# A change to a kernel

A Trainium2 kernel in Tile. Each change is traced through the code before it is run; then its result is given, and at the end why.

## The inputs

From the reference program:

~~~python
D_MODEL = 1024
BATCH = 1
SEQ = 1024
DEPTH = 1
CHUNK = 64
Q_BLOCK = 128
ATT_WIDTH = D_MODEL // 2
N_DIFF_HEADS = 4
DIFF_HEAD_DIM = ATT_WIDTH // (2 * N_DIFF_HEADS)
GMLP_WIDTH = D_MODEL - ATT_WIDTH
N_GMLP_GROUPS = 4
GMLP_GROUP_DIM = GMLP_WIDTH // N_GMLP_GROUPS
GMLP_CHUNK = 128
IN_WIDTH = 3 * ATT_WIDTH + 2 * GMLP_WIDTH
D_FF = 2816
CONV_WIDTH = 3
ROPE_THETA = 10000.0
LN_EPS = 1e-5
DEEPNORM_ALPHA = (2 * DEPTH) ** 0.25
DEEPNORM_BETA = (8 * DEPTH) ** -0.25
kernel_name = "hybrid_diffattn_gmlp_convffn_deepnorm"
_first_inputs = setup_inputs
_narrow_inputs = setup_inputs
~~~

The reference program's inputs, by name, type and shape:

~~~text
x: float32 [1, 1024, 1024]
w_in: float32 [1, 1024, 2560]
lambda_q1: float32 [1, 64]
lambda_k1: float32 [1, 64]
lambda_q2: float32 [1, 64]
lambda_k2: float32 [1, 64]
subln_g: float32 [1, 128]
gmlp_ln_g: float32 [1, 512]
gmlp_ln_b: float32 [1, 512]
w_spatial: float32 [1, 4, 128, 128]
b_spatial: float32 [1, 4, 128]
w_out: float32 [1, 1024, 1024]
ln1_g: float32 [1, 1024]
ln1_b: float32 [1, 1024]
w_gate: float32 [1, 1024, 2816]
w_up: float32 [1, 1024, 2816]
conv_w: float32 [1, 3, 2816]
conv_b: float32 [1, 2816]
w_down: float32 [1, 2816, 1024]
ln2_g: float32 [1, 1024]
ln2_b: float32 [1, 1024]
~~~

## The kernel

This version passes the check below.

~~~python
import math
from contextlib import ExitStack
import concourse.bass as bass
import concourse.tile as tile
from concourse import mybir
from concourse.masks import make_identity
from concourse._compat import with_exitstack
F32 = mybir.dt.float32
F32R = mybir.dt.float32r
BF16 = mybir.dt.bfloat16
AF = mybir.ActivationFunctionType
ALU = mybir.AluOpType
AX = mybir.AxisListType
P = 128
S = 1024
D = 1024
DFF = 2816
NK = D // P
NT = S // P
NF = DFF // P
H = 4
DV = 128
ATT = 512
EPS = 1e-5
ALPHA = 2.0 ** 0.25
LAMBDA_INIT = 0.8 - 0.6 * math.exp(-0.3 * 0)
QSCALE = 0.125
NEG = -1.0e30
G = 2
@with_exitstack
def hybrid_layer_kernel(
    ctx: ExitStack,
    tc: tile.TileContext,
    xT: bass.AP,
    x: bass.AP,
    w_vz: bass.AP,
    w_qk: bass.AP,
    lams: bass.AP,
    subln_g: bass.AP,
    gln_g: bass.AP,
    gln_b: bass.AP,
    w_sT: bass.AP,
    b_sT: bass.AP,
    w_out: bass.AP,
    ln1_g: bass.AP,
    ln1_b: bass.AP,
    w_gate: bass.AP,
    w_up: bass.AP,
    conv_w: bass.AP,
    conv_b: bass.AP,
    w_down: bass.AP,
    ln2_g: bass.AP,
    ln2_b: bass.AP,
    cos_t: bass.AP,
    sin_t: bass.AP,
    out: bass.AP,
):
    nc = tc.nc
    V = nc.vector
    A = nc.scalar
    PE = nc.tensor
    GP = nc.gpsimd
    def release(pool):
        pool.release()
    const = ctx.enter_context(tc.tile_pool(name="const", bufs=1))
    ypool = ctx.enter_context(tc.tile_pool(name="ypool", bufs=8))
    xpool = ctx.enter_context(tc.tile_pool(name="xpool", bufs=20, side="right"))
    ps1p = ctx.enter_context(tc.tile_pool(name="ps1p", bufs=4, space=bass.MemoryType.PSUM))
    ps2p = ctx.enter_context(tc.tile_pool(name="ps2p", bufs=2, space=bass.MemoryType.PSUM))
    uid = [0]
    def nm(s):
        uid[0] += 1
        return f"{s}{uid[0]}"
    def ps1():
        return ps1p.tile([P, 512], F32, tag="ps1", name=nm("ps1_"))
    def ps2():
        return ps2p.tile([P, 2, 512], F32, tag="ps2", name=nm("ps2_"))
    def xslot(shape, name, dt=F32R):
        return xpool.tile(shape, dt, tag="xs", name=nm(name))
    def yslot(shape, name):
        return ypool.tile(shape, F32, tag="ys", name=nm(name))
    def bc_row(ap, n):
        return ap.rearrange("(o n) -> o n", o=1).broadcast_to([P, n])
    def split(hi, lo, src, lo_eng=None):
        A.activation(hi, src, AF.Copy)
        (lo_eng or V).tensor_tensor(lo, src, hi.bitcast(F32), op=ALU.subtract)
    def mm3(po, lhs, rhs, start, stop):
        (lh, ll), (rh, rl) = lhs, rhs
        PE.matmul(po, lhsT=lh, rhs=rh, start=start, stop=False)
        PE.matmul(po, lhsT=lh, rhs=rl, start=False, stop=False)
        PE.matmul(po, lhsT=ll, rhs=rh, start=False, stop=stop)
    ident = const.tile([P, P], F32, name="ident")
    ones = const.tile([P, P], F32, name="ones")
    mhalf = const.tile([P, 16], F32, name="mhalf")
    m_l = const.tile([P, P], BF16, name="m_l")
    m_r = const.tile([P, 64], BF16, name="m_r")
    lam4 = const.tile([P, 4, 64], F32, name="lam4")
    nlam = const.tile([P, 1], F32, name="nlam")
    sg = const.tile([P, 1], F32, name="sg")
    cw = const.tile([P, NF, 3], F32, name="cw")
    cb = const.tile([P, NF], F32, name="cb")
    zp = tc.alloc_tile_pool(name="zp", bufs=1)
    xt = []
    zw = {}
    def load_x(k):
        raw = zp.tile([P, S], F32, tag="xraw", name=nm("xraw"), bufs=3)
        t = (xslot([P, S], "xh"), xslot([P, S], "xl"))
        n = 2 if k == 0 else 1
        for j in range(n):
            c = slice(j * S // n, (j + 1) * S // n)
            A.dma_start(raw[:, c], xT[k * P : (k + 1) * P, c])
            split(t[0][:, c], t[1][:, c], raw[:, c])
        xt.append(t)
    def load_zw(c, k):
        raw = zp.tile([P, 512], F32, tag="zraw", name=nm("zraw"), bufs=3)
        nc.sync.dma_start(raw, w_vz[k * P : (k + 1) * P, c * 512 : (c + 1) * 512])
        t = zp.tile([P, 2, 512], F32R, tag="zw", name=nm("zw"), bufs=12)
        split(t[:, 0], t[:, 1], raw)
        zw[c, k] = (t[:, 0], t[:, 1])
    def xtok(k, t):
        return tuple(a[:, t * P : (t + 1) * P] for a in xt[k])
    for k in range(NK):
        load_zw(1, k)
        load_x(k)
        if k == 0:
            make_identity(nc, ident)
            V.memset(ones, 1.0)
            V.memset(mhalf, -0.5)
            GP.memset(m_l, 0.0)
            GP.memset(m_l[0:1, 0:64], 1.0)
            GP.memset(m_r, 0.0)
            GP.memset(m_r[0:1, :], NEG)
    glg = zp.tile([P, ATT], F32, name="glg")
    glb = zp.tile([P, ATT], F32, name="glb")
    wsr = zp.tile([P, H, P], F32, name="wsr")
    ws = zp.tile([P, 2, H, P], F32R, name="ws")
    bs = zp.tile([P, H], F32, name="bs")
    GP.dma_start(glg, bc_row(gln_g, ATT))
    GP.dma_start(glb, bc_row(gln_b, ATT))
    GP.dma_start(wsr, w_sT)
    GP.dma_start(bs, b_sT)
    GP.dma_start(lam4, lams.rearrange("(o a) b -> o a b", o=1).broadcast_to([P, 4, 64]))
    GP.dma_start(sg, subln_g)
    GP.dma_start(cw, conv_w)
    GP.dma_start(cb, conv_b)
    GP.affine_select(
        wsr, wsr, pattern=[[0, H], [1, P]], compare_op=ALU.is_ge, fill=0.0, base=0, channel_multiplier=-1
    )
    split(ws[:, 0], ws[:, 1], wsr)
    def proj_tok(c, evac):
        pts = [ps1() for _ in range(4)]
        for k in range(NK):
            for t in range(4):
                mm3(pts[t], xtok(k, t), zw[c, k], k == 0, k == NK - 1)
        for t in range(4):
            evac(t, pts[t])
        for t in range(4, NT, 2):
            pt = ps2()
            for j in range(2):
                for k in range(NK):
                    mm3(pt[:, j], xtok(k, t + j), zw[c, k], k == 0, k == NK - 1)
                evac(t + j, pt[:, j])
    ub = [yslot([P, 2, ATT], "ub") for _ in range(4)]
    def evac_u(t, pt):
        A.activation(ub[t // 2][:, t % 2, :], pt, AF.Gelu)
    proj_tok(1, evac_u)
    for k in range(NK):
        load_zw(2, k)
    vg = {}
    def evac_vg(t, pt):
        cs, tt = t // 4, t % 4
        g32 = zp.tile([P, H, P], F32, tag="g32", name=nm("g32"), bufs=3)
        A.activation(g32, pt.rearrange("p (g d) -> p g d", g=H), AF.Gelu)
        st = zp.tile([P, H, 6], F32, tag="st", name=nm("st"), bufs=2)
        mv = zp.tile([P, H, 2], F32, tag="mv", name=nm("mv"), bufs=2)
        rs = zp.tile([P, H], F32, tag="rs", name=nm("rs"), bufs=2)
        for g in range(H):
            V.bn_stats(st[:, g, :], g32[:, g, :])
        for g in range(H):
            V.bn_aggr(mv[:, g, :], st[:, g, :])
        V.tensor_scalar(rs, mv[:, :, 1], EPS, None, op0=ALU.add)
        GP.tensor_tensor(rs, rs, mhalf[:, 0:H], op=ALU.pow)
        for g in range(H):
            V.tensor_scalar(
                g32[:, g, :], g32[:, g, :], mv[:, g, 0:1], rs[:, g : g + 1], op0=ALU.subtract, op1=ALU.mult
            )
        gf = g32.rearrange("p g d -> p (g d)")
        V.tensor_tensor(gf, gf, glg, op=ALU.mult)
        V.tensor_tensor(gf, gf, glb, op=ALU.add)
        if tt == 0:
            for gp in range(2):
                vg[cs, gp] = (xslot([P, 4, 256], "vgh"), xslot([P, 4, 256], "vgl"))
        for gp in range(2):
            hi, lo = vg[cs, gp]
            split(hi[:, tt, :], lo[:, tt, :], gf[:, gp * 256 : (gp + 1) * 256])
        if tt == 3:
            gate(cs)
    def gate(cs):
        for g in range(H):
            pt = ps1()
            po = pt.rearrange("p (c d) -> p c d", c=4)
            rhs = tuple(a[:, :, (g % 2) * P : (g % 2 + 1) * P] for a in vg[cs, g // 2])
            mm3(po, (ws[:, 0, g, :], ws[:, 1, g, :]), rhs, True, True)
            for j in range(2):
                u = ub[cs * 2 + j][:, :, g * P : (g + 1) * P]
                V.scalar_tensor_tensor(
                    u, po[:, 2 * j : 2 * j + 2, :], bs[:, g : g + 1], u, op0=ALU.add, op1=ALU.mult
                )
    proj_tok(2, evac_vg)
    for k in range(NK):
        load_zw(0, k)
    vr = [yslot([P, 2, ATT], "vr") for _ in range(4)]
    def evac_v(t, pt):
        (A.copy if t % 2 else V.tensor_copy)(vr[t // 2][:, t % 2, :], pt)
    proj_tok(0, evac_v)
    release(zp)
    stk = tc.alloc_tile_pool(name="stk", bufs=11, reuse_waits="tile")
    qp = tc.alloc_tile_pool(name="qp", bufs=1, reuse_waits="tile")
    cos_s = qp.tile([P, S], F32, name="cos_s")
    sin_s = qp.tile([P, S], F32, name="sin_s")
    nc.sync.dma_start(cos_s, cos_t)
    nc.sync.dma_start(sin_s, sin_t)
    nstk = [0]
    def stack(name):
        nstk[0] += 1
        if nstk[0] <= 11:
            return stk.tile([P, S], F32R, tag="stk", name=nm(name))
        return xslot([P, S], name)
    stacks = []
    LOW, HIGH = slice(0, 64), slice(64, 128)
    def rope(pt, cols):
        t1 = qp.tile([P, 512], F32, tag="t1", name=nm("t1"), bufs=3)
        t2 = qp.tile([P, 512], F32, tag="t2", name=nm("t2"), bufs=3)
        V.tensor_tensor(t1, pt, cos_s[:, cols], op=ALU.mult)
        for b in range(0, P, 64):
            lo, hi = slice(b, b + 32), slice(b + 32, b + 64)
            V.tensor_tensor(t2[lo], pt[hi], sin_s[hi, cols], op=ALU.mult)
            V.tensor_tensor(t2[hi], pt[lo], sin_s[lo, cols], op=ALU.mult)
        GP.tensor_tensor(t1, t1, t2, op=ALU.add)
        return t1
    def sub(out_, a, b):
        V.tensor_tensor(out_, a, b.bitcast(F32), op=ALU.subtract)
    for h in range(H):
        wt = []
        for e in (h, H + h):
            raw = qp.tile([P, NK, P], F32, tag="qraw", name=nm("qraw"), bufs=2)
            nc.sync.dma_start(raw, w_qk[e])
            w = qp.tile([P, 2, NK, P], F32R, tag="qw", name=nm("qw"), bufs=2)
            split(w[:, 0], w[:, 1], raw)
            wt.append(w)
        q0, q1, k0, k1, kl = (stack(n) for n in ("qs0_", "qs1_", "kh0_", "kh1_", "kl"))
        stacks.append((q0, q1, k0, k1, kl))
        for sel in range(2):
            for half in range(2):
                cols = slice(half * 512, (half + 1) * 512)
                pt = ps1()
                for k in range(NK):
                    w = wt[sel]
                    mm3(pt, (w[:, 0, k], w[:, 1, k]), tuple(a[:, cols] for a in xt[k]), k == 0, k == NK - 1)
                r = rope(pt, cols)
                if sel == 0:
                    A.copy(q0[LOW, cols], r[LOW])
                    A.copy(q1[HIGH, cols], r[HIGH])
                    sub(q0[HIGH, cols], r[LOW], q0[LOW, cols])
                    sub(q1[LOW, cols], r[HIGH], q1[HIGH, cols])
                else:
                    A.copy(k0[LOW, cols], r[LOW])
                    A.copy(k1[HIGH, cols], r[HIGH])
                    A.copy(k0[HIGH, cols], r[LOW])
                    A.copy(k1[LOW, cols], r[HIGH])
                    sub(kl[LOW, cols], r[LOW], k0[LOW, cols])
                    sub(kl[HIGH, cols], r[HIGH], k1[HIGH, cols])
    release(qp)
    ap = tc.alloc_tile_pool(name="ap", bufs=1, reuse_waits="tile")
    lt = ap.tile([P, 64], F32, name="lt")
    ls = ap.tile([P, 2], F32, name="ls")
    for j in range(2):
        V.tensor_tensor(lt, lam4[:, 2 * j, :], lam4[:, 2 * j + 1, :], op=ALU.mult)
        V.tensor_reduce(ls[:, j : j + 1], lt, axis=AX.X, op=ALU.add)
    A.activation(ls, ls, AF.Exp)
    V.tensor_tensor(nlam, ls[:, 1:2], ls[:, 0:1], op=ALU.subtract)
    V.tensor_scalar(nlam, nlam, LAMBDA_INIT, None, op0=ALU.subtract)
    V.tensor_scalar(sg, sg, 1.0 - LAMBDA_INIT, None, op0=ALU.mult)
    oT = {}
    def softmax_block(h, qb, sm):
        q0, q1, k0, k1, kl = stacks[h]
        L = (qb + 1) * P
        nb = 1 if L <= 512 else 2
        n = L // nb
        nn = max(n, 256)
        qc = slice(qb * P, (qb + 1) * P)
        mx = ap.tile([P, 2], F32, tag="mx", name=nm("mx"), bufs=4)
        ps = []
        for j, (qs, kh, rows) in enumerate(((q0, k0, LOW), (q1, k1, HIGH))):
            sc = ps2()
            for b in range(nb):
                kc = slice(b * n, b * n + nn)
                last = b == nb - 1
                PE.matmul(sc[:, b, 0:nn], lhsT=qs[:, qc], rhs=kh[:, kc], start=True, stop=False)
                if last:
                    PE.matmul(sc[:, b, n - 64 : n], lhsT=m_l, rhs=m_r, start=False, stop=False)
                PE.matmul(sc[:, b, 0:nn], lhsT=qs[rows, qc], rhs=kl[rows, kc], start=False, stop=True)
            V.tensor_reduce(mx[:, j : j + 1], sc[:, 0:nb, 0:n], axis=AX.XY, op=ALU.max)
            V.tensor_scalar(mx[:, j : j + 1], mx[:, j : j + 1], -QSCALE, None, op0=ALU.mult)
            p = ap.tile([P, S], F32, tag=f"p{j}", name=nm(f"p{j}_"), bufs=2)
            A.activation(
                p[:, 0:L].rearrange("p (b n) -> p b n", b=nb),
                sc[:, 0:nb, 0:n],
                AF.Exp,
                bias=mx[:, j : j + 1],
                scale=QSCALE,
                accum_out=sm[:, j : j + 1],
            )
            ps.append(p)
        nr = ap.tile([P, 1], F32, tag="nr", name=nm("nr"), bufs=4)
        V.reciprocal(nr, sm[:, 1:2])
        V.tensor_scalar(nr, nr, sm[:, 0:1], nlam[:, 0:1], op0=ALU.mult, op1=ALU.mult)
        a = ps[0]
        V.scalar_tensor_tensor(a[:, 0:L], ps[1][:, 0:L], nr[:, 0:1], ps[0][:, 0:L], op0=ALU.mult, op1=ALU.add)
        return a
    def attend(h, i, a, sm, vh, vl):
        nkt = 2 * i + 2
        po = ps1()
        for kg in range(nkt // 2):
            hi = ap.tile([P, 2, 2, P], F32R, tag="ath", name=nm("ath"), bufs=5)
            lo = ap.tile([P, 2, 2, P], F32R, tag="atl", name=nm("atl"), bufs=5)
            pt = ps1().rearrange("p (k j q) -> p k j q", k=2, j=2)
            full = kg < i
            for kk in range(2):
                kt = 2 * kg + kk
                for j in range(2):
                    if full or j >= kk:
                        PE.transpose(pt[:, kk, j, :], a[j][:, kt * P : (kt + 1) * P], ident)
            if full:
                split(hi, lo, pt)
            else:
                split(hi[:, 0], lo[:, 0], pt[:, 0])
                split(hi[:, 1, 1], lo[:, 1, 1], pt[:, 1, 1])
                GP.memset(hi[:, 1, 0].bitcast(F32), 0.0)
                GP.memset(lo[:, 1, 0].bitcast(F32), 0.0)
            for kk in range(2):
                kt = 2 * kg + kk
                mm3(po[:, 0:256], (vh[:, kt, :], vl[:, kt, :]), (hi[:, kk], lo[:, kk]), kt == 0, kt == nkt - 1)
        o = ap.tile([P, 256], F32, tag="o", name=nm("o"), bufs=2)
        sq = ap.tile([P, 256], F32, tag="sq", name=nm("sq"), bufs=2)
        A.copy(o, po[:, 0:256])
        A.activation(sq, po[:, 0:256], AF.Square)
        pq = ps1()
        for j in range(2):
            PE.matmul(pq[:, j : j + 1], lhsT=sq[:, j * P : (j + 1) * P], rhs=ones[:, 0:1], start=True, stop=True)
        rs = ap.tile([P, 2], F32, tag="rs", name=nm("rs"), bufs=4)
        s0 = sm[:, :, 0]
        V.scalar_tensor_tensor(rs, s0, EPS, s0, op0=ALU.mult, op1=ALU.mult)
        V.scalar_tensor_tensor(rs, pq[:, 0:2], 1.0 / DV, rs, op0=ALU.mult, op1=ALU.add)
        GP.tensor_tensor(rs, rs, mhalf[:, 0:2], op=ALU.pow)
        dg = ap.tile([P, 2, P], F32, tag="dg", name=nm("dg"), bufs=2)
        for j in range(2):
            GP.tensor_scalar(dg[:, j, :], ident, rs[:, j : j + 1], None, op0=ALU.mult)
        pb = ps1()
        PE.matmul(pb[:, 0:256], lhsT=ones, rhs=dg.rearrange("p j q -> p (j q)"), start=True, stop=True)
        V.scalar_tensor_tensor(o, o, sg[:, 0:1], pb[:, 0:256], op0=ALU.mult, op1=ALU.mult)
        half = i // 2
        if i % 2 == 0:
            oT[h, half] = xslot([P, 2, 512], "oT")
        t = oT[h, half]
        c = slice((i % 2) * 256, (i % 2 + 1) * 256)
        split(t[:, 0, c], t[:, 1, c], o, lo_eng=GP)
    pend = None
    for h in range(H):
        vh, vl = xslot([P, NT, DV], "vh"), xslot([P, NT, DV], "vl")
        for j in range(4):
            split(
                vh[:, 2 * j : 2 * j + 2, :], vl[:, 2 * j : 2 * j + 2, :], vr[j][:, :, h * DV : (h + 1) * DV], lo_eng=GP
            )
        for i in range(4):
            sm = ap.tile([P, 2, 2], F32, tag="sm", name=nm("sm"), bufs=4)
            a = [softmax_block(h, 2 * i + j, sm[:, j, :]) for j in range(2)]
            if pend is not None:
                attend(*pend)
            pend = (h, i, a, sm, vh, vl)
    attend(*pend)
    release(ap)
    release(stk)
    op = tc.alloc_tile_pool(name="op", bufs=1, reuse_waits="tile")
    obT = {}
    for half in range(2):
        for g in range(H):
            t = op.tile([P, 2, 512], F32R, tag="obT", name=nm("obT"), bufs=8)
            pt = ps1()
            for c in range(4):
                cc = half * 4 + c
                PE.transpose(pt[:, c * P : (c + 1) * P], ub[cc // 2][:, cc % 2, g * P : (g + 1) * P], ident)
            split(t[:, 0], t[:, 1], pt)
            obT[g, half] = t
    def load_row(pool, ap_, name):
        t = pool.tile([P, D], F32, name=name)
        GP.dma_start(t, bc_row(ap_, D))
        return t
    g1 = load_row(op, ln1_g, "g1")
    b1 = load_row(op, ln1_b, "b1")
    x1 = []
    stats = []
    x1T = {}
    def lnorm(pool, r, st, o, g, b):
        mv = pool.tile([P, 2], F32, tag="mv", name=nm("mv"), bufs=3)
        V.bn_aggr(mv, st)
        rs = pool.tile([P, 1], F32, tag="rs", name=nm("rs"), bufs=3)
        V.tensor_scalar(rs, mv[:, 1:2], EPS, None, op0=ALU.add)
        GP.tensor_tensor(rs, rs, mhalf[:, 0:1], op=ALU.pow)
        for c in (slice(0, 512), slice(512, 1024)):
            V.tensor_scalar(o[:, c], r[:, c], mv[:, 0:1], rs[:, 0:1], op0=ALU.subtract, op1=ALU.mult)
            V.tensor_tensor(o[:, c], o[:, c], g[:, c], op=ALU.mult)
            V.tensor_tensor(o[:, c], o[:, c], b[:, c], op=ALU.add)
    for c in range(2):
        cols = slice(c * 512, (c + 1) * 512)
        wo = {}
        for e in (4, 5, 6, 7, 0, 1, 2, 3):
            raw = op.tile([P, 512], F32, tag="oraw", name=nm("oraw"), bufs=3)
            nc.sync.dma_start(raw, w_out[e * P : (e + 1) * P, cols])
            w = op.tile([P, 2, 512], F32R, tag="ow", name=nm("ow"), bufs=8)
            split(w[:, 0], w[:, 1], raw)
            wo[e] = (w[:, 0], w[:, 1])
        for t in range(NT):
            xn = op.tile([P, 512], F32, tag="xn", name=nm("xn"), bufs=3)
            A.dma_start(xn, x[t * P : (t + 1) * P, cols])
            pt = ps1()
            tk = slice((t % 4) * P, (t % 4 + 1) * P)
            for n, e in enumerate((4, 5, 6, 7, 0, 1, 2, 3)):
                src = oT[e, t // 4] if e < 4 else obT[e - 4, t // 4]
                mm3(pt, (src[:, 0, tk], src[:, 1, tk]), wo[e], n == 0, n == 7)
            if c == 0:
                x1.append(yslot([P, D], "x1"))
                stats.append(op.tile([P, 2, 6], F32, tag="stt", name=nm("stt"), bufs=8))
            V.scalar_tensor_tensor(x1[t][:, cols], xn, ALPHA, pt, op0=ALU.mult, op1=ALU.add)
            V.bn_stats(stats[t][:, c, :], x1[t][:, cols])
            if c == 0:
                continue
            lnorm(op, x1[t], stats[t], x1[t], g1, b1)
            half = t // 4
            if t % 4 == 0:
                for ep in range(4):
                    x1T[half, ep] = (xslot([P, 2, 512], "x1h"), xslot([P, 2, 512], "x1l"))
            for eg in range(2):
                pt = ps1().rearrange("p (e q) -> p e q", e=4)
                for e in range(4):
                    PE.transpose(pt[:, e, :], x1[t][:, (eg * 4 + e) * P : (eg * 4 + e + 1) * P], ident)
                for k in range(2):
                    hi, lo = x1T[half, eg * 2 + k]
                    split(hi[:, :, tk], lo[:, :, tk], pt[:, 2 * k : 2 * k + 2, :])
    release(op)
    fp = tc.alloc_tile_pool(name="fp", bufs=1, reuse_waits="tile")
    g2 = load_row(fp, ln2_g, "g2")
    b2 = load_row(fp, ln2_b, "b2")
    def load_gu(w, f):
        raw = fp.tile([P, NK, P], F32, tag="raw", name=nm("raw"), bufs=3)
        nc.sync.dma_start(raw, w[f])
        t = fp.tile([P, 2, NK, P], F32R, tag="gu", name=nm("gu"), bufs=3)
        split(t[:, 0], t[:, 1], raw)
        return t
    def up_gate(f):
        res = []
        for w in (w_gate, w_up):
            wt = load_gu(w, f)
            pt = ps2()
            for half in range(2):
                for k in range(NK):
                    rhs = tuple(a[:, k % 2, :] for a in x1T[half, k // 2])
                    mm3(pt[:, half], (wt[:, 0, k], wt[:, 1, k]), rhs, k == 0, k == NK - 1)
            res.append(pt.rearrange("p a b -> p (a b)"))
        pg, pu = res
        c = fp.tile([P, S], F32, tag="c", name=nm("c"), bufs=3)
        A.activation(c, pg, AF.Identity, scale=cw[:, f, 2:3], bias=cb[:, f : f + 1])
        V.scalar_tensor_tensor(c[:, 1:S], pg[:, 0 : S - 1], cw[:, f, 1:2], c[:, 1:S], op0=ALU.mult, op1=ALU.add)
        V.scalar_tensor_tensor(c[:, 2:S], pg[:, 0 : S - 2], cw[:, f, 0:1], c[:, 2:S], op0=ALU.mult, op1=ALU.add)
        A.activation(c, c, AF.Silu)
        V.tensor_tensor(c, c, pu, op=ALU.mult)
        yh, yl = xslot([P, S], "yh"), xslot([P, S], "yl")
        split(yh, yl, c)
        raw = fp.tile([P, D], F32, tag="raw", name=nm("raw"), bufs=3)
        nc.sync.dma_start(raw, w_down[f * P : (f + 1) * P, :])
        wd = fp.tile([P, 2, D], F32R, tag="wd", name=nm("wd"), bufs=3)
        split(wd[:, 0], wd[:, 1], raw)
        return (yh, yl), wd
    def down(first, grp, last):
        for t in range(NT):
            tk = slice(t * P, (t + 1) * P)
            st = None
            if last:
                st = fp.tile([P, 2, 6], F32, tag="st", name=nm("st"), bufs=3)
            for c in range(2):
                cols = slice(c * 512, (c + 1) * 512)
                pt = ps1()
                for n, ((yh, yl), wd) in enumerate(grp):
                    mm3(pt, (yh[:, tk], yl[:, tk]), (wd[:, 0, cols], wd[:, 1, cols]), n == 0, n == len(grp) - 1)
                acc = x1[t][:, cols]
                if first:
                    V.scalar_tensor_tensor(acc, acc, ALPHA, pt, op0=ALU.mult, op1=ALU.add)
                else:
                    V.tensor_tensor(acc, acc, pt, op=ALU.add)
                if last:
                    V.bn_stats(st[:, c, :], acc)
            if last:
                o = fp.tile([P, D], F32, tag="o", name=nm("o"), bufs=1)
                lnorm(fp, x1[t], st, o, g2, b2)
                nc.sync.dma_start(out[tk, :], o)
    pend = None
    cur = []
    for f in range(NF):
        cur.append(up_gate(f))
        if pend is not None:
            down(*pend)
            pend = None
        if len(cur) == G or f == NF - 1:
            pend = (f < G, cur, f == NF - 1)
            cur = []
    down(*pend)
    release(fp)
def kernel(**inputs):
    import numpy as np
    import concourse.bacc as _bacc
    from concourse.bass_utils import run_bass_kernel_spmd as _run
    def lay(a):
        return np.ascontiguousarray(a)
    v = {n: np.asarray(a) for n, a in inputs.items()}
    x = v["x"][0]
    w_in = v["w_in"][0]
    def tiles(w, n):
        return lay(w.reshape(NK, P, n, P).transpose(2, 1, 0, 3))
    half = 32
    e = np.arange(0, 64, 2, dtype=np.float32) / np.float32(64)
    inv = np.float32(1.0) / np.power(10000.0, e.astype(np.float64)).astype(np.float32)
    ang = (np.arange(S, dtype=np.float32)[None, :] * inv[:, None]).astype(np.float64)
    cos = np.cos(ang).astype(np.float32)
    sin = np.sin(ang).astype(np.float32)
    arrays = {
        "xT": lay(x.T),
        "x": lay(x),
        "w_vz": lay(w_in[:, 1024:]),
        "w_qk": tiles(w_in[:, :1024], 8),
        "lams": lay(np.concatenate([v["lambda_q1"], v["lambda_k1"], v["lambda_q2"], v["lambda_k2"]], axis=0)),
        "subln_g": lay(v["subln_g"][0].reshape(P, 1)),
        "gln_g": lay(v["gmlp_ln_g"][0]),
        "gln_b": lay(v["gmlp_ln_b"][0]),
        "w_sT": lay(v["w_spatial"][0].transpose(2, 0, 1)),
        "b_sT": lay(v["b_spatial"][0].T),
        "w_out": lay(v["w_out"][0]),
        "ln1_g": lay(v["ln1_g"][0]),
        "ln1_b": lay(v["ln1_b"][0]),
        "w_gate": tiles(v["w_gate"][0], NF),
        "w_up": tiles(v["w_up"][0], NF),
        "conv_w": lay(v["conv_w"][0].reshape(3, NF, P).transpose(2, 1, 0)),
        "conv_b": lay(v["conv_b"][0].reshape(NF, P).T),
        "w_down": lay(v["w_down"][0]),
        "ln2_g": lay(v["ln2_g"][0]),
        "ln2_b": lay(v["ln2_b"][0]),
        "cos_t": lay(np.concatenate([cos] * 4, axis=0)),
        "sin_t": lay(np.concatenate([sin, -sin] * 2, axis=0)),
    }
    nc = _bacc.Bacc("TRN2", target_bir_lowering=False, num_devices=1)
    args = [nc.dram_tensor(n, a.shape, F32, kind="ExternalInput").ap() for n, a in arrays.items()]
    args.append(nc.dram_tensor("out", (S, D), F32, kind="ExternalOutput").ap())
    with tile.TileContext(nc) as tc:
        hybrid_layer_kernel(tc, *args)
    r = _run(nc, [arrays], core_ids=[0])
    return np.asarray(r.results[0]["out"]).reshape(1, S, D)
~~~

## The check

Each version is built for the chip and then run in the instruction-level simulator with its race detector on. The run must end, and the outputs must be finite and agree with the reference within bounds. A version can fail by a data race, a semaphore race, a deadlock, NaN or inf, wrong values, a read of memory that it has not written, or a refusal by the build. The simulator fills memory that was never written with NaN and refuses most reads of bytes that still belong to an earlier tile. Tile gives a tile its slot at its first write; tiles of one tag take their slots in the order in which the code first writes them, while other ready work may be reordered; a deadlock over slots is found when the kernel is built.

## Change 1, to the kernel above

~~~diff
--- before.py
+++ after.py
@@ -27,6 +27,7 @@
 QSCALE = 0.125
 NEG = -1.0e30
 G = 2
+EV = ("AA", "AA")
 @with_exitstack
 def hybrid_layer_kernel(
     ctx: ExitStack,
@@ -65,16 +66,24 @@
     const = ctx.enter_context(tc.tile_pool(name="const", bufs=1))
     ypool = ctx.enter_context(tc.tile_pool(name="ypool", bufs=8))
     xpool = ctx.enter_context(tc.tile_pool(name="xpool", bufs=20, side="right"))
-    ps1p = ctx.enter_context(tc.tile_pool(name="ps1p", bufs=4, space=bass.MemoryType.PSUM))
-    ps2p = ctx.enter_context(tc.tile_pool(name="ps2p", bufs=2, space=bass.MemoryType.PSUM))
     uid = [0]
     def nm(s):
         uid[0] += 1
         return f"{s}{uid[0]}"
+    psum = []
+    def open_psum(n1, n2):
+        for p in reversed(psum):
+            p.release()
+        psum[:] = [
+            tc.alloc_tile_pool(
+                name=nm(f"psum{w}_"), bufs=b, space=bass.MemoryType.PSUM, reuse_waits="tile" if psum else "pool"
+            )
+            for w, b in ((1, n1), (2, n2))
+        ]
     def ps1():
-        return ps1p.tile([P, 512], F32, tag="ps1", name=nm("ps1_"))
+        return psum[0].tile([P, 512], F32, tag="ps1", name=nm("ps1_"))
     def ps2():
-        return ps2p.tile([P, 2, 512], F32, tag="ps2", name=nm("ps2_"))
+        return psum[1].tile([P, 2, 512], F32, tag="ps2", name=nm("ps2_"))
     def xslot(shape, name, dt=F32R):
         return xpool.tile(shape, dt, tag="xs", name=nm(name))
     def yslot(shape, name):
@@ -89,6 +98,7 @@
         PE.matmul(po, lhsT=lh, rhs=rh, start=start, stop=False)
         PE.matmul(po, lhsT=lh, rhs=rl, start=False, stop=False)
         PE.matmul(po, lhsT=ll, rhs=rh, start=False, stop=stop)
+    open_psum(4, 2)
     ident = const.tile([P, P], F32, name="ident")
     ones = const.tile([P, P], F32, name="ones")
     mhalf = const.tile([P, 16], F32, name="mhalf")
@@ -147,25 +157,26 @@
         wsr, wsr, pattern=[[0, H], [1, P]], compare_op=ALU.is_ge, fill=0.0, base=0, channel_multiplier=-1
     )
     split(ws[:, 0], ws[:, 1], wsr)
-    def proj_tok(c, evac):
-        pts = [ps1() for _ in range(4)]
-        for k in range(NK):
+    def proj_tok(c, evac, mid=None, nxt=None):
+        for base in (0, 4):
+            if base == 0:
+                pts = [ps1() for _ in range(4)]
+            else:
+                pp = [ps2() for _ in range(2)]
+                pts = [p[:, j] for p in pp for j in range(2)]
+            for k in range(NK):
+                if base and nxt is not None:
+                    load_zw(nxt, k)
+                for t in range(4):
+                    mm3(pts[t], xtok(k, base + t), zw[c, k], k == 0, k == NK - 1)
+            if base == 0 and mid is not None:
+                mid()
             for t in range(4):
-                mm3(pts[t], xtok(k, t), zw[c, k], k == 0, k == NK - 1)
-        for t in range(4):
-            evac(t, pts[t])
-        for t in range(4, NT, 2):
-            pt = ps2()
-            for j in range(2):
-                for k in range(NK):
-                    mm3(pt[:, j], xtok(k, t + j), zw[c, k], k == 0, k == NK - 1)
-                evac(t + j, pt[:, j])
+                evac(base + t, pts[t])
     ub = [yslot([P, 2, ATT], "ub") for _ in range(4)]
     def evac_u(t, pt):
         A.activation(ub[t // 2][:, t % 2, :], pt, AF.Gelu)
-    proj_tok(1, evac_u)
-    for k in range(NK):
-        load_zw(2, k)
+    proj_tok(1, evac_u, nxt=2)
     vg = {}
     def evac_vg(t, pt):
         cs, tt = t // 4, t % 4
@@ -193,8 +204,6 @@
         for gp in range(2):
             hi, lo = vg[cs, gp]
             split(hi[:, tt, :], lo[:, tt, :], gf[:, gp * 256 : (gp + 1) * 256])
-        if tt == 3:
-            gate(cs)
     def gate(cs):
         for g in range(H):
             pt = ps1()
@@ -206,13 +215,12 @@
                 V.scalar_tensor_tensor(
                     u, po[:, 2 * j : 2 * j + 2, :], bs[:, g : g + 1], u, op0=ALU.add, op1=ALU.mult
                 )
-    proj_tok(2, evac_vg)
-    for k in range(NK):
-        load_zw(0, k)
+    proj_tok(2, evac_vg, nxt=0)
+    gate(0)
     vr = [yslot([P, 2, ATT], "vr") for _ in range(4)]
     def evac_v(t, pt):
         (A.copy if t % 2 else V.tensor_copy)(vr[t // 2][:, t % 2, :], pt)
-    proj_tok(0, evac_v)
+    proj_tok(0, evac_v, mid=lambda: gate(1))
     release(zp)
     stk = tc.alloc_tile_pool(name="stk", bufs=11, reuse_waits="tile")
     qp = tc.alloc_tile_pool(name="qp", bufs=1, reuse_waits="tile")
@@ -238,8 +246,8 @@
             V.tensor_tensor(t2[hi], pt[lo], sin_s[lo, cols], op=ALU.mult)
         GP.tensor_tensor(t1, t1, t2, op=ALU.add)
         return t1
-    def sub(out_, a, b):
-        V.tensor_tensor(out_, a, b.bitcast(F32), op=ALU.subtract)
+    def sub(out_, a, b, scale=1.0):
+        V.scalar_tensor_tensor(out_, a, scale, b.bitcast(F32), op0=ALU.mult, op1=ALU.subtract)
     for h in range(H):
         wt = []
         for e in (h, H + h):
@@ -259,10 +267,10 @@
                     mm3(pt, (w[:, 0, k], w[:, 1, k]), tuple(a[:, cols] for a in xt[k]), k == 0, k == NK - 1)
                 r = rope(pt, cols)
                 if sel == 0:
-                    A.copy(q0[LOW, cols], r[LOW])
-                    A.copy(q1[HIGH, cols], r[HIGH])
-                    sub(q0[HIGH, cols], r[LOW], q0[LOW, cols])
-                    sub(q1[LOW, cols], r[HIGH], q1[HIGH, cols])
+                    A.activation(q0[LOW, cols], r[LOW], AF.Copy, scale=QSCALE)
+                    A.activation(q1[HIGH, cols], r[HIGH], AF.Copy, scale=QSCALE)
+                    sub(q0[HIGH, cols], r[LOW], q0[LOW, cols], QSCALE)
+                    sub(q1[LOW, cols], r[HIGH], q1[HIGH, cols], QSCALE)
                 else:
                     A.copy(k0[LOW, cols], r[LOW])
                     A.copy(k1[HIGH, cols], r[HIGH])
@@ -272,6 +280,7 @@
                     sub(kl[HIGH, cols], r[HIGH], k1[HIGH, cols])
     release(qp)
     ap = tc.alloc_tile_pool(name="ap", bufs=1, reuse_waits="tile")
+    open_psum(2, 3)
     lt = ap.tile([P, 64], F32, name="lt")
     ls = ap.tile([P, 2], F32, name="ls")
     for j in range(2):
@@ -282,82 +291,141 @@
     V.tensor_scalar(nlam, nlam, LAMBDA_INIT, None, op0=ALU.subtract)
     V.tensor_scalar(sg, sg, 1.0 - LAMBDA_INIT, None, op0=ALU.mult)
     oT = {}
-    def softmax_block(h, qb, sm):
-        q0, q1, k0, k1, kl = stacks[h]
+    blocks = [(h, qb) for h in range(H) for qb in range(NT)]
+    NB = len(blocks)
+    st_pair = {}
+    st_sc, st_mx, st_p, st_a, st_sm, st_tr, st_at, st_o = {}, {}, {}, {}, {}, {}, {}, {}
+    def dims(qb):
         L = (qb + 1) * P
         nb = 1 if L <= 512 else 2
-        n = L // nb
-        nn = max(n, 256)
+        return L, nb, L // nb
+    def scores(n, j):
+        h, qb = blocks[n]
+        q0, q1, k0, k1, kl = stacks[h]
+        qs, kh, rows = ((q0, k0, LOW), (q1, k1, HIGH))[j]
+        L, nb, w = dims(qb)
+        ww = max(w, 256)
         qc = slice(qb * P, (qb + 1) * P)
-        mx = ap.tile([P, 2], F32, tag="mx", name=nm("mx"), bufs=4)
-        ps = []
-        for j, (qs, kh, rows) in enumerate(((q0, k0, LOW), (q1, k1, HIGH))):
+        if nb == 2:
             sc = ps2()
-            for b in range(nb):
-                kc = slice(b * n, b * n + nn)
-                last = b == nb - 1
-                PE.matmul(sc[:, b, 0:nn], lhsT=qs[:, qc], rhs=kh[:, kc], start=True, stop=False)
-                if last:
-                    PE.matmul(sc[:, b, n - 64 : n], lhsT=m_l, rhs=m_r, start=False, stop=False)
-                PE.matmul(sc[:, b, 0:nn], lhsT=qs[rows, qc], rhs=kl[rows, kc], start=False, stop=True)
-            V.tensor_reduce(mx[:, j : j + 1], sc[:, 0:nb, 0:n], axis=AX.XY, op=ALU.max)
-            V.tensor_scalar(mx[:, j : j + 1], mx[:, j : j + 1], -QSCALE, None, op0=ALU.mult)
-            p = ap.tile([P, S], F32, tag=f"p{j}", name=nm(f"p{j}_"), bufs=2)
-            A.activation(
-                p[:, 0:L].rearrange("p (b n) -> p b n", b=nb),
-                sc[:, 0:nb, 0:n],
-                AF.Exp,
-                bias=mx[:, j : j + 1],
-                scale=QSCALE,
-                accum_out=sm[:, j : j + 1],
-            )
-            ps.append(p)
+        elif j == 0:
+            sc = st_pair[n] = ps2()
+        else:
+            sc = st_pair[n]
+        st_sc[n, j] = sc[:, j : j + 1, 0:w] if nb == 1 else sc[:, :, 0:w]
+        for b in range(nb):
+            kc = slice(b * w, b * w + ww)
+            o = sc[:, j if nb == 1 else b, :]
+            PE.matmul(o[:, 0:ww], lhsT=qs[:, qc], rhs=kh[:, kc], start=True, stop=False)
+            if b == nb - 1:
+                PE.matmul(o[:, w - 64 : w], lhsT=m_l, rhs=m_r, start=False, stop=False)
+            PE.matmul(o[:, 0:ww], lhsT=qs[rows, qc], rhs=kl[rows, kc], start=False, stop=True)
+    def rowmax(n, j):
+        h, qb = blocks[n]
+        L, nb, w = dims(qb)
+        if j == 0:
+            st_mx[n] = ap.tile([P, 2], F32, tag="mx", name=nm("mx"), bufs=4)
+        mx = st_mx[n]
+        if nb == 2:
+            V.tensor_reduce(mx[:, j : j + 1], st_sc[n, j], axis=AX.XY, op=ALU.max, negate=True)
+        elif j == 1:
+            V.tensor_reduce(mx, st_pair[n][:, :, 0:w], axis=AX.X, op=ALU.max, negate=True)
+    def expo(n, j):
+        h, qb = blocks[n]
+        L, nb, w = dims(qb)
+        sc = st_sc.pop((n, j))
+        if j == 0 and qb % 2 == 0:
+            st_sm[h, qb // 2] = ap.tile([P, 2, 2], F32, tag="sm", name=nm("sm"), bufs=5)
+        sm = st_sm[h, qb // 2][:, qb % 2, :]
+        p = xslot([P, S], "p0_", F32) if j == 0 else ap.tile([P, S], F32, tag="p1", name=nm("p1_"), bufs=3)
+        A.activation(
+            p[:, 0:L].rearrange("p (b n) -> p b n", b=nb),
+            sc,
+            AF.Exp,
+            bias=st_mx[n][:, j : j + 1],
+            accum_out=sm[:, j : j + 1],
+        )
+        st_p[n, j] = p
+    def combine(n):
+        h, qb = blocks[n]
+        L, nb, w = dims(qb)
+        sm = st_sm[h, qb // 2][:, qb % 2, :]
+        p0, p1 = st_p.pop((n, 0)), st_p.pop((n, 1))
         nr = ap.tile([P, 1], F32, tag="nr", name=nm("nr"), bufs=4)
         V.reciprocal(nr, sm[:, 1:2])
-        V.tensor_scalar(nr, nr, sm[:, 0:1], nlam[:, 0:1], op0=ALU.mult, op1=ALU.mult)
-        a = ps[0]
-        V.scalar_tensor_tensor(a[:, 0:L], ps[1][:, 0:L], nr[:, 0:1], ps[0][:, 0:L], op0=ALU.mult, op1=ALU.add)
-        return a
-    def attend(h, i, a, sm, vh, vl):
+        V.scalar_tensor_tensor(nr, sm[:, 0:1], nlam[:, 0:1], nr, op0=ALU.mult, op1=ALU.mult)
+        V.scalar_tensor_tensor(p0[:, 0:L], p1[:, 0:L], nr[:, 0:1], p0[:, 0:L], op0=ALU.mult, op1=ALU.add)
+        st_a[n] = p0
+    def at_tiles(h, i):
+        if (h, i) not in st_at:
+            st_at[h, i] = [ap.tile([P, 4, 2, P], F32, tag="at", name=nm("at"), bufs=4) for _ in range((2 * i + 5) // 4)]
+            GP.memset(st_at[h, i][-1][:, (2 * i + 1) % 4, 0], 0.0)
+        return st_at[h, i]
+    def transp(n, part):
+        h, qb = blocks[n]
+        i, j = qb // 2, qb % 2
+        m = min(4, qb + 1 - part * 4)
+        if m <= 0:
+            return
+        pt = ps1().rearrange("p (k q) -> p k q", k=4)
+        for k in range(m):
+            kt = part * 4 + k
+            PE.transpose(pt[:, k, :], st_a[n][:, kt * P : (kt + 1) * P], ident)
+        st_tr[n, part] = (pt, m)
+    def evac(n, part):
+        if (n, part) not in st_tr:
+            return
+        h, qb = blocks[n]
+        pt, m = st_tr.pop((n, part))
+        t = at_tiles(h, qb // 2)[part]
+        (A.copy if EV[n % 2][part] == "A" else V.tensor_copy)(t[:, 0:m, qb % 2, :], pt[:, 0:m, :])
+    def attend(h, i):
         nkt = 2 * i + 2
         po = ps1()
-        for kg in range(nkt // 2):
-            hi = ap.tile([P, 2, 2, P], F32R, tag="ath", name=nm("ath"), bufs=5)
-            lo = ap.tile([P, 2, 2, P], F32R, tag="atl", name=nm("atl"), bufs=5)
-            pt = ps1().rearrange("p (k j q) -> p k j q", k=2, j=2)
-            full = kg < i
-            for kk in range(2):
-                kt = 2 * kg + kk
-                for j in range(2):
-                    if full or j >= kk:
-                        PE.transpose(pt[:, kk, j, :], a[j][:, kt * P : (kt + 1) * P], ident)
-            if full:
-                split(hi, lo, pt)
-            else:
-                split(hi[:, 0], lo[:, 0], pt[:, 0])
-                split(hi[:, 1, 1], lo[:, 1, 1], pt[:, 1, 1])
-                GP.memset(hi[:, 1, 0].bitcast(F32), 0.0)
-                GP.memset(lo[:, 1, 0].bitcast(F32), 0.0)
-            for kk in range(2):
-                kt = 2 * kg + kk
-                mm3(po[:, 0:256], (vh[:, kt, :], vl[:, kt, :]), (hi[:, kk], lo[:, kk]), kt == 0, kt == nkt - 1)
-        o = ap.tile([P, 256], F32, tag="o", name=nm("o"), bufs=2)
-        sq = ap.tile([P, 256], F32, tag="sq", name=nm("sq"), bufs=2)
+        at = st_at.pop((h, i))
+        for kt in range(nkt):
+            PE.matmul(
+                po[:, 0:256],
+                lhsT=vr[kt // 2][:, kt % 2, h * DV : (h + 1) * DV],
+                rhs=at[kt // 4][:, kt % 4],
+                start=kt == 0,
+                stop=kt == nkt - 1,
+            )
+        st_o[h, i] = po
+    def norm_o(h, i):
+        po = st_o[h, i]
+        o = ap.tile([P, 256], F32, tag="o", name=nm("o"), bufs=3)
+        sq = ap.tile([P, 256], F32, tag="sq", name=nm("sq"), bufs=1)
         A.copy(o, po[:, 0:256])
         A.activation(sq, po[:, 0:256], AF.Square)
+        st_o[h, i] = (o, sq)
+    def norm_ssq(h, i):
+        o, sq = st_o[h, i]
         pq = ps1()
         for j in range(2):
             PE.matmul(pq[:, j : j + 1], lhsT=sq[:, j * P : (j + 1) * P], rhs=ones[:, 0:1], start=True, stop=True)
+        st_o[h, i] = (o, pq)
+    def norm_rs(h, i):
+        o, pq = st_o[h, i]
         rs = ap.tile([P, 2], F32, tag="rs", name=nm("rs"), bufs=4)
-        s0 = sm[:, :, 0]
+        s0 = st_sm.pop((h, i))[:, :, 0]
         V.scalar_tensor_tensor(rs, s0, EPS, s0, op0=ALU.mult, op1=ALU.mult)
         V.scalar_tensor_tensor(rs, pq[:, 0:2], 1.0 / DV, rs, op0=ALU.mult, op1=ALU.add)
         GP.tensor_tensor(rs, rs, mhalf[:, 0:2], op=ALU.pow)
+        st_o[h, i] = (o, rs)
+    def norm_dg(h, i):
+        o, rs = st_o[h, i]
         dg = ap.tile([P, 2, P], F32, tag="dg", name=nm("dg"), bufs=2)
         for j in range(2):
-            GP.tensor_scalar(dg[:, j, :], ident, rs[:, j : j + 1], None, op0=ALU.mult)
+            V.tensor_scalar(dg[:, j, :], ident, rs[:, j : j + 1], None, op0=ALU.mult)
+        st_o[h, i] = (o, dg)
+    def norm_pb(h, i):
+        o, dg = st_o[h, i]
         pb = ps1()
         PE.matmul(pb[:, 0:256], lhsT=ones, rhs=dg.rearrange("p j q -> p (j q)"), start=True, stop=True)
+        st_o[h, i] = (o, pb)
+    def norm_end(h, i):
+        o, pb = st_o.pop((h, i))
         V.scalar_tensor_tensor(o, o, sg[:, 0:1], pb[:, 0:256], op0=ALU.mult, op1=ALU.mult)
         half = i // 2
         if i % 2 == 0:
@@ -365,21 +433,44 @@
         t = oT[h, half]
         c = slice((i % 2) * 256, (i % 2 + 1) * 256)
         split(t[:, 0, c], t[:, 1, c], o, lo_eng=GP)
-    pend = None
-    for h in range(H):
-        vh, vl = xslot([P, NT, DV], "vh"), xslot([P, NT, DV], "vl")
-        for j in range(4):
-            split(
-                vh[:, 2 * j : 2 * j + 2, :], vl[:, 2 * j : 2 * j + 2, :], vr[j][:, :, h * DV : (h + 1) * DV], lo_eng=GP
-            )
-        for i in range(4):
-            sm = ap.tile([P, 2, 2], F32, tag="sm", name=nm("sm"), bufs=4)
-            a = [softmax_block(h, 2 * i + j, sm[:, j, :]) for j in range(2)]
-            if pend is not None:
-                attend(*pend)
-            pend = (h, i, a, sm, vh, vl)
-    attend(*pend)
+    def at_blk(f, n, *a):
+        if 0 <= n < NB:
+            f(n, *a)
+    def at_pair(f, n):
+        if 0 <= n < NB and n % 2 == 1:
+            f(blocks[n][0], blocks[n][1] // 2)
+    with tc.manual_schedule():
+        for n in range(NB + 8):
+            small = 0 <= n < NB and blocks[n][1] < 4
+            at_blk(scores, n, 0)
+            if small:
+                at_blk(scores, n, 1)
+            at_blk(transp, n - 2, 0)
+            at_blk(transp, n - 2, 1)
+            at_pair(norm_dg, n - 6)
+            at_blk(rowmax, n, 0)
+            if small:
+                at_blk(rowmax, n, 1)
+            at_blk(expo, n, 0)
+            if small:
+                at_blk(expo, n, 1)
+            at_blk(evac, n - 2, 0)
+            if not small:
+                at_blk(scores, n, 1)
+            at_blk(combine, n - 1)
+            if not small:
+                at_blk(rowmax, n, 1)
+            at_blk(evac, n - 2, 1)
+            if not small:
+                at_blk(expo, n, 1)
+            at_pair(norm_rs, n - 5)
+            at_pair(norm_end, n - 7)
+            at_pair(attend, n - 3)
+            at_pair(norm_o, n - 3)
+            at_pair(norm_ssq, n - 4)
+            at_pair(norm_pb, n - 6)
     release(ap)
+    open_psum(4, 2)
     release(stk)
     op = tc.alloc_tile_pool(name="op", bufs=1, reuse_waits="tile")
     obT = {}
@@ -411,6 +502,19 @@
             V.tensor_scalar(o[:, c], r[:, c], mv[:, 0:1], rs[:, 0:1], op0=ALU.subtract, op1=ALU.mult)
             V.tensor_tensor(o[:, c], o[:, c], g[:, c], op=ALU.mult)
             V.tensor_tensor(o[:, c], o[:, c], b[:, c], op=ALU.add)
+    def x1_transp(t):
+        half = t // 4
+        tk = slice((t % 4) * P, (t % 4 + 1) * P)
+        if t % 4 == 0:
+            for ep in range(4):
+                x1T[half, ep] = (xslot([P, 2, 512], "x1h"), xslot([P, 2, 512], "x1l"))
+        for eg in range(2):
+            pt = ps1().rearrange("p (e q) -> p e q", e=4)
+            for e in range(4):
+                PE.transpose(pt[:, e, :], x1[t][:, (eg * 4 + e) * P : (eg * 4 + e + 1) * P], ident)
+            for k in range(2):
+                hi, lo = x1T[half, eg * 2 + k]
+                split(hi[:, :, tk], lo[:, :, tk], pt[:, 2 * k : 2 * k + 2, :])
     for c in range(2):
         cols = slice(c * 512, (c + 1) * 512)
         wo = {}
@@ -422,7 +526,7 @@
             wo[e] = (w[:, 0], w[:, 1])
         for t in range(NT):
             xn = op.tile([P, 512], F32, tag="xn", name=nm("xn"), bufs=3)
-            A.dma_start(xn, x[t * P : (t + 1) * P, cols])
+            nc.sync.dma_start(xn, x[t * P : (t + 1) * P, cols])
             pt = ps1()
             tk = slice((t % 4) * P, (t % 4 + 1) * P)
             for n, e in enumerate((4, 5, 6, 7, 0, 1, 2, 3)):
@@ -436,17 +540,10 @@
             if c == 0:
                 continue
             lnorm(op, x1[t], stats[t], x1[t], g1, b1)
-            half = t // 4
-            if t % 4 == 0:
-                for ep in range(4):
-                    x1T[half, ep] = (xslot([P, 2, 512], "x1h"), xslot([P, 2, 512], "x1l"))
-            for eg in range(2):
-                pt = ps1().rearrange("p (e q) -> p e q", e=4)
-                for e in range(4):
-                    PE.transpose(pt[:, e, :], x1[t][:, (eg * 4 + e) * P : (eg * 4 + e + 1) * P], ident)
-                for k in range(2):
-                    hi, lo = x1T[half, eg * 2 + k]
-                    split(hi[:, :, tk], lo[:, :, tk], pt[:, 2 * k : 2 * k + 2, :])
+            if t >= 2:
+                x1_transp(t - 2)
+    x1_transp(NT - 2)
+    x1_transp(NT - 1)
     release(op)
     fp = tc.alloc_tile_pool(name="fp", bufs=1, reuse_waits="tile")
     g2 = load_row(fp, ln2_g, "g2")
@@ -510,11 +607,13 @@
         if pend is not None:
             down(*pend)
             pend = None
-        if len(cur) == G or f == NF - 1:
+        if f == NF - 1 or (len(cur) == G and f != NF - 2):
             pend = (f < G, cur, f == NF - 1)
             cur = []
     down(*pend)
     release(fp)
+    for p in reversed(psum):
+        p.release()
 def kernel(**inputs):
     import numpy as np
     import concourse.bacc as _bacc
~~~

### Trace

1. Hunks in order.
- `EV = ("AA", "AA")`: engine choice for evacuating transposes.
- `open_psum`: one PSUM pool of 1-bank tiles, one of 2-bank tiles; called (4,2), then (2,3), then (4,2).
- `proj_tok`: k-outer second half over two `ps2` tiles, `nxt` loads inside, `mid` hook. `gate(0)` moves behind `proj_tok(2)`, `gate(1)` into `proj_tok(0)`.
- `sub` and the q copies take QSCALE.
- Attention: one softmax/attend pair becomes a pipeline of stages over 32 blocks inside `tc.manual_schedule()`. Tags: xs (p0, oT), p1, at, sm, mx, nr, o, sq, dg, rs, ps1, ps2.
- `x1_transp` runs two tiles late; `xn` loads move to the sync queue.
- The grouping condition for `down`; a final PSUM release.

2. PSUM size: 4 + 2·2 = 8 banks, and 2 + 3·2 = 8 banks. Both equal the 8 banks of 2 KiB that the Trainium skill's PSUM page gives. Each use closes the old pools before opening new ones, and no ps1/ps2 handle made under the old pair is read after the switch: the last qk `pt` is consumed by `rope` before `open_psum(2, 3)`.

3. vg slots: xs has 20; `xt` holds 16 and `vg[0,*]` 4. Does `vg[1,0]`, first written at t = 4, wait for ever on `gate(0)`, now coded after it? `gate(0)` needs ws, ub, bs, ps1 and vg[0]. The four ps1 tiles of base 0 have been evacuated, and base 4 uses ps2. This region is outside `manual_schedule`, so `gate(0)` is ready work that may overtake. `g32` (3 buffers) may fill, but `gate` takes none. It closes.

4. zw has 12 buffers. With `nxt=2` the loads of chunk 2 begin in base 4 of chunk 1: 8 held, 4 free, then slots free as the k-outer loop finishes each `zw[1,k]`. At k = 4 the load needs `zw[1,0]`, whose last reader is the k = 0 matmul group, earlier in code. Closed.

5. Scaling: `A.activation(q0[LOW, cols], r[LOW], AF.Copy, scale=QSCALE)`, and the residual is `r·0.125 − hi`. A power of two leaves rounding alone. The exponential drops its scale and its bias is the negated maximum from `negate=True`. The products agree with the old ones.

6. Small blocks: for qb < 4, w = 128…512 and both halves sit in banks 0 and 1 of one `ps2` tile. `st_sc` is `[P,1,w]`, matching `p[:, 0:L]` with nb = 1; `rowmax` at j = 1 reduces both banks along X into `[P,2]`. For qb = 0, ww = 256 writes more than is read, and k columns 0:256 exist. Closed.

7. at tiles: i = 0 gives (5)//4 = 1 tile, i = 3 gives 11//4 = 2. The memset covers kt = 2i+1, j = 0, the one column block that the even query block does not evacuate (m = qb+1 = 2i+1). Everything `attend` reads is written.

8. xs slots in attention: at most 9 stacks, six oT tiles by the end of head 2, and about three p0: 18 of 20. In head 3: 5 + 8 + 3 = 16. The p0 of block n−2 is last read by `transp(n-2, …)`, which precedes `expo(n, 0)`. Closed.

9. ps1 slots inside `manual_schedule`: two only. `at_pair` fires only for an odd argument, so:
- odd n: `norm_dg(n-6)`, `norm_ssq(n-4)`, `norm_pb(n-6)`;
- even n: `norm_rs(n-5)`, `norm_end(n-7)`, `attend(n-3)`, `norm_o(n-3)`.
`norm_ssq` takes a ps1 tile (pq) whose reader is `norm_rs`, one iteration later. `norm_pb` takes one (pb) whose reader is `norm_end`, also one iteration later. Are both slots therefore occupied when an even iteration begins?

10. Early trips. n = 5: `norm_ssq(1)` takes one; `norm_pb(-1)` does nothing. n = 6: `transp(4,0)` takes the other slot. `transp(4,1)` (m = 1) can follow once `evac(4,0)` on ScalarE has emptied it, since ScalarE's earlier `expo(6,0)` depends on `rowmax(6,0)` and on scores issued before. So n = 6 can proceed if slots are given by availability. n = 7: `norm_ssq(3)` and `norm_pb(1)` take both slots. n = 8: qb = 0, small. `transp(6,0)` is issued before `norm_rs(3)`. VectorE needs only `rowmax(8,·)`, whose scores both precede `transp`, and `combine(7)`; it can reach `norm_rs(3)` and free pq. With per-engine order this trip survives; a slot taken strictly in code order would already be missing here.

11. Middle trip, n = 12. At n = 11, `norm_ssq(7)` takes pq and `norm_pb(5)` takes pb; both slots are held. n = 12 has qb = 4, L = 640, so nb = 2 and `small` is false. The code order is:
- TensorE: `scores(12,0)`, `transp(10,0)`, … then `scores(12,1)`.
- VectorE: `rowmax(12,0)`, `combine(11)`, `rowmax(12,1)`, `norm_rs(7)`, `norm_end(5)`.
`transp(10,0)` calls `ps1()` and needs the slot of pq or pb. Pq's last reader is `V.scalar_tensor_tensor(rs, pq[:, 0:2], …)` in `norm_rs(7)`; pb's is `norm_end(5)`. Both stand on VectorE behind `rowmax(12,1)`, which reduces `st_sc[n, j]` written by `scores(12,1)`. Those matmuls stand on TensorE behind `transp(10,0)`.

12. Can anything break that ring? No other ps1 tile is live: `attend(8…)` does not fire at n = 11, and the transposes of n = 11 were evacuated within that trip by `evac(n - 2, 0)`. `scores(12,1)` uses ps2, so it would be free to run only if TensorE's order could change. `EV` puts evacuations on ScalarE, which does not read pq or pb. The ring is `transp(10,0)` → slot → `norm_rs(7)` → `rowmax(12,1)` → `scores(12,1)` → `transp(10,0)`. It needs only that the block keeps each engine's written order. The definition of `manual_schedule` is not printed; its name and the hand-interleaved stages indicate kept order, and step 10's stricter reading stalls even earlier. The finding stands on that reading.

13. Remaining places. `x1_transp` trails by two and the calls for NT−2 and NT−1 follow the loop; at its second group oT half 0 (4 slots) is already free, giving 4 + 16 = 20 xs. With NF = 22, f = 20 has `len(cur) == 1`, so the groups are unchanged. The new `xn` queue alters no bytes. Pool `ap` shrinks: at 16 KiB and p1 12 KiB replace 20 KiB of ath/atl and 16 KiB of p0/p1.

14. Weighing: values, coverage and space close. The one fault is the slot cycle on the two ps1 buffers, with pq and pb both held across an odd-to-even boundary while a transpose ahead of their readers asks for a third. It does not depend on timing. The forecast is a deadlock over slots, expected to be found when the kernel is built; the remaining doubt is whether the scheduler reorders inside the manual block.

Verdict before the run: it deadlocks (chance of passing: 17 in 100).

### Result

The version deadlocked.

~~~text
DeadlockException: Deadlock detected!
Tile ps1_352_2258 (needed by I-2259, InstMatmult from kernel.py::373) is waiting for a slot of tag 'ps1' of pool 'psum1_233' (bufs=2); all of that tag's slots are held by ps1_349_2247, ps1_350_2250.
If the tiles on a line above must be live at the same time, raise bufs= for their tag or give some of them another tag.
  line 661, in kernel: with tile.TileContext(nc) as tc:
~~~

## Trying a fix

Step 11 found this. Line 373 is the transpose in transp; counting nm() calls makes ps1_352 transp(10,0), ps1_349 the pq of norm_ssq(7), and ps1_350 the pb of norm_pb(5). norm_rs must read pq before VectorE reaches rowmax(12,1).

~~~diff
--- before.py
+++ after.py
@@ -459,4 +459,5 @@
                 at_blk(scores, n, 1)
             at_blk(combine, n - 1)
+            at_pair(norm_rs, n - 5)
             if not small:
                 at_blk(rowmax, n, 1)
@@ -464,5 +465,4 @@
             if not small:
                 at_blk(expo, n, 1)
-            at_pair(norm_rs, n - 5)
             at_pair(norm_end, n - 7)
             at_pair(attend, n - 3)
~~~

VectorE now frees pq after rowmax(n,0) and combine(n-1), neither of which needs a later transpose. One slot serves both transposes, since ScalarE evacuates the first behind expo(n,0); norm_end then frees pb. Buffer counts are unchanged, and xs peaks at no more than 9 + 8 + 3 = 20. The remaining risk is a later fault hidden by this stop, in values or in the pool switches. Chance of passing: 86 in 100.

The patched version passed the check.

The run confirms that the earlier `norm_rs` breaks the ring for the checker; the patched version was not run on a chip. The patch cures the fault. It gives up only the old VectorE order, in which `rowmax(n,1)` came first. The try's "must read pq before" overstates: freeing pb would also do, so `at_pair(norm_end, n - 7)` ahead of the second `rowmax` is another place to mend, untested here.

## Why change 1 failed

The rule comes from the message and the code: a tag with `bufs=2` cannot admit a third tile while the readers that would free the two follow it through a dependency. Before the change `ps1` had four buffers, `attend` wrote the readers of `pq` and `pb` ahead of any later block's transposes, and no manual block was used. That this block keeps each engine's written order is implied by the result, not printed.

On a chip. The build stops while the instructions are being ordered, so no program exists and nothing reaches a chip.

The trace in hindsight. Steps 9 and 11 decided it, and the run stopped at the trip that step 11 names.

Step 8 overcounts, harmlessly, when it adds six oT tiles to nine stacks. Nine stacks live in xs until the scores of n = 23, when `norm_end` has reached only block 15, so four oT tiles exist. Nine, four and three make 16, not 18; the sixth oT tile comes at n = 28. The head 3 sum overcounts in the same way: the five stacks live to n = 31, when six oT tiles exist, not eight.

Step 12 leaned on the unprinted `manual_schedule`; the result agrees with kept engine order. The stricter reading in step 10, under which n = 8 already lacks a slot, is refuted by the stall at n = 12. The patched version passed, which settles the slot doubt of step 3.

To carry over. When a hand-ordered pipeline shares a tag with a fixed number of slots across stages, list for each trip the tiles held and check that a reader that frees a slot can run without first passing, on any engine's order, the instruction that waits for that slot. Do this for each branch of the trip, since here the small blocks survive and the first large one that meets both held tiles does not.
